# A change to a kernel

A Trainium2 kernel in Tile. Each change is traced through the code before it is run; then its result is given, and at the end why.

## The inputs

From the reference program:

~~~python
D_MODEL = 1024
BATCH = 1
SEQ = 512
DEPTH = 2
DEC_BATCH = 8
DEC_SEQ = 4
PAST_LEN = 2048
PAGE_SIZE = 128
N_MIXERS = 2
N_DELTA_LAYERS = (DEPTH + 1) // 2
N_SWA_LAYERS = DEPTH // 2
DN_QK_HEADS = 8
DN_V_HEADS = 16
DN_V_PER_QK = DN_V_HEADS // DN_QK_HEADS
DN_HEAD_K = 128
DN_HEAD_V = 128
DN_KEY_DIM = DN_QK_HEADS * DN_HEAD_K
DN_VAL_DIM = DN_V_HEADS * DN_HEAD_V
DN_CONV_DIM = 2 * DN_KEY_DIM + DN_VAL_DIM
DN_CONV = 4
DN_CHUNK = 64
DN_IN_DIM = DN_CONV_DIM + DN_VAL_DIM + 2 * DN_V_HEADS
SWA_HEADS = 16
SWA_KV_HEADS = 4
SWA_GROUPS = SWA_HEADS // SWA_KV_HEADS
SWA_HEAD_DIM = 64
SWA_QKV_DIM = (SWA_HEADS + 2 * SWA_KV_HEADS) * SWA_HEAD_DIM
SWA_SCALE = SWA_HEAD_DIM ** -0.5
WINDOW = 128
D_FF = -(-8 * D_MODEL // (3 * 256)) * 256
RMS_EPS = 1e-6
L2_EPS = 1e-6
kernel_name = "hybrid_gdn_swa_sink_alibi_step"
_drawn_inputs = setup_inputs
def setup_inputs(seed: int = 0) -> dict:
    key = jax.random.key(seed)
    ks = jax.random.split(key, 26)
    f32 = jnp.float32
    nrm = lambda k, shape, scale: jax.random.normal(k, shape, f32) * scale
    NA, NB = N_DELTA_LAYERS, N_SWA_LAYERS
    cache_rows = min(WINDOW, PAST_LEN)
    dt = jnp.exp(jax.random.uniform(ks[13], (NA, DN_V_HEADS), f32, math.log(1e-3), math.log(1e-1)))
    return {
        "x_prompt": nrm(ks[0], (BATCH, SEQ, D_MODEL), 1.0),
        "x_sample": nrm(ks[1], (DEC_BATCH, DEC_SEQ, D_MODEL), 1.0),
        "state_conv": nrm(ks[2], (NA, DEC_BATCH, DN_CONV - 1, DN_CONV_DIM), 1.0),
        "state_delta": nrm(ks[3], (NA, DEC_BATCH, DN_V_HEADS, DN_HEAD_K, DN_HEAD_V), 0.5),
        "cache_k": nrm(ks[4], (NB, DEC_BATCH, cache_rows, SWA_KV_HEADS, SWA_HEAD_DIM), 1.0),
        "cache_v": nrm(ks[5], (NB, DEC_BATCH, cache_rows, SWA_KV_HEADS, SWA_HEAD_DIM), 1.0),
        "norm_mix": 1.0 + nrm(ks[6], (DEPTH, D_MODEL), 0.05),
        "norm_ffn": 1.0 + nrm(ks[7], (DEPTH, D_MODEL), 0.05),
        "norm_final": 1.0 + nrm(ks[8], (D_MODEL,), 0.05),
        "dn_w_in": nrm(ks[9], (NA, D_MODEL, DN_IN_DIM), D_MODEL ** -0.5),
        "dn_conv_w": nrm(ks[10], (NA, DN_CONV, DN_CONV_DIM), DN_CONV ** -0.5),
        "dn_a_log": jnp.log(jax.random.uniform(ks[11], (NA, DN_V_HEADS), f32, 1.0, 16.0)),
        "dn_dt_bias": dt + jnp.log(-jnp.expm1(-dt)),
        "dn_norm_w": 1.0 + nrm(ks[12], (NA, DN_HEAD_V), 0.05),
        "dn_w_out": nrm(ks[14], (NA, DN_VAL_DIM, D_MODEL), DN_VAL_DIM ** -0.5),
        "swa_w_qkv": nrm(ks[15], (NB, D_MODEL, SWA_QKV_DIM), D_MODEL ** -0.5),
        "swa_b_qkv": nrm(ks[16], (NB, SWA_QKV_DIM), 0.02),
        "swa_sinks": nrm(ks[17], (NB, SWA_HEADS), 1.0),
        "swa_w_o": nrm(ks[18], (NB, SWA_HEADS * SWA_HEAD_DIM, D_MODEL), (SWA_HEADS * SWA_HEAD_DIM) ** -0.5),
        "swa_b_o": nrm(ks[19], (NB, D_MODEL), 0.02),
        "ffn_w_gu": nrm(ks[20], (DEPTH, D_MODEL, 2 * D_FF), D_MODEL ** -0.5),
        "ffn_w_down": nrm(ks[21], (DEPTH, D_FF, D_MODEL), D_FF ** -0.5),
    }
def setup_inputs(seed=0):
    import zlib
    import numpy as np
    out = dict(_drawn_inputs(seed))
    spreads = {}
    factors = {'swa_b_qkv': 2.82, 'swa_sinks': 3.278, 'swa_b_o': 3.445}
    for name, (base, spread) in spreads.items():
        noise = np.random.default_rng([zlib.crc32(name.encode()), seed]).standard_normal(out[name].shape)
        drawn = base * np.exp(spread * noise) if base else spread * noise
        out[name] = __import__('jax').numpy.asarray(drawn.astype(out[name].dtype))
    for name, factor in factors.items():
        out[name] = (out[name] * factor).astype(out[name].dtype)
    return out
~~~

## The kernel

This version passes the check below. Parts that the changes do not touch are left out, as marked.

~~~python
from contextlib import ExitStack
import numpy as np
import concourse.bass as bass
import concourse.tile as tile
from concourse import mybir
from concourse._compat import with_exitstack
F32 = mybir.dt.float32
F32R = mybir.dt.float32r
BF16 = mybir.dt.bfloat16
AF = mybir.ActivationFunctionType
ALU = mybir.AluOpType
P = 128
SEQ = 512
NB = 8
NT = 4
TOK = SEQ + NB * NT
CUT = 256
HALVES = ((0, CUT), (CUT, TOK))
DM = 1024
KD = DM // P
DFF = 2816
KF = DFF // P
NCH = SEQ // P
CONVW = 3 + SEQ + NB * (3 + NT)
YW = CONVW - 3
YS = 3 + SEQ
EPS = 1e-6
PREB = 2
SGB = 2
VBB = 7
KQB = 3
ACC, PT = 2, 2
QB = 6
WRAW, WHI = 3, 3
PLAN = ("ba kq0 rn gt t0 p0 kq1 v0 s0 m0 t1 p1 c0 v1 kq2 z0 o0 s1 m1 t2 "
        "p2 c1 v2 kq3 z1 o1 s2 m2 t3 c2 v3 p3 z2 z3 o2 s3 m3 c3 wa wb o3")
PLAN_A = "kv q0 q3 a0 q1 a1 q2 a3 q5 q4 a2 s0 q6 q7 a7 s1 a6 a4 a5 w0 w1"
NEG = -1.0e30
def _layout(fields):
    out, off = {}, 0
    for name, n in fields:
        out[name] = (off, n)
        off += n
    return out, off
PAR, PAR_N = _layout([
    ("norm", 40), ("taps", 128), ("dnw", 1), ("bqkv", 12), ("bo", 8),
    ("sink", 16), ("sinks", 4), ("alog", 68), ("dtb", 68),
])
KON, KON_N = _layout([
    ("ident", 128), ("delta", 8), ("selba", 32), ("selS", 32), ("selJ", 2), ("partk", 1), ("partu", 1), ("slopes", 4),
])
KG, KG_N = _layout([
    ("maskp", 256), ("masks", 256), ("utri", 128), ("utris", 128), ("onesb", 128), ("sel", 5),
])
KA, KA_N = _layout([("rel", 256), ("rels", 160)])
def hw(f):
    return HALVES[f][1] - HALVES[f][0]
def hc(f):
    return slice(*HALVES[f])
SLOPES = [float(np.float32(2.0 ** (-8.0 * (i + 1) / 16))) for i in range(16)]
@with_exitstack
def kernel_body(
    ctx: ExitStack,
    tc: tile.TileContext,
    xT, par_d, kon_d, kg_d, ka_d, sconv, sdelta, ckT_d, cv_d,
    w_in, w_ba, w_out, w_qkv, w_o, w_gu, w_dn,
    yT, cs_out, sp_out, ss_out, kT_out, vT_out,
):
    nc = tc.nc
    PS = bass.MemoryType.PSUM
    PE, DVE, ACT, POOL = nc.tensor, nc.vector, nc.scalar, nc.gpsimd
    cpool = ctx.enter_context(tc.tile_pool(name="cpool", bufs=1))
    wpool = ctx.enter_context(tc.tile_pool(name="wpool", bufs=2))
    hpool = ctx.enter_context(tc.tile_pool(name="hpool", bufs=1))
    tpool = ctx.enter_context(tc.tile_pool(name="tpool", bufs=2))
    pools = {}
    def psum_pools(stack, **bufs):
        for tag, n in bufs.items():
            pools[tag] = stack.enter_context(tc.tile_pool(name=f"ps_{tag}", bufs=n, space=PS))
    dpool = ctx.enter_context(tc.tile_pool(name="dpool", bufs=2, space=bass.MemoryType.DRAM))
    def bank(tag, name):
        return pools[tag].tile([P, 512], F32, tag=tag, name=name)
    def tmp(tag, name):
        return tpool.tile([P, CONVW + 5], F32, tag=tag, name=name, bufs=3 if tag == "y" else PREB)
    par = cpool.tile([P, PAR_N], F32, name="par")
    kon = cpool.tile([P, KON_N], F32, name="kon")
    ones = cpool.tile([P, P], F32, name="ones")
    DVE.memset(ones, 1.0)
    mhalf = cpool.tile([P, 17], F32, name="mhalf")
    DVE.memset(mhalf, -0.5)
    ACT.activation(cpool.tile([P, 1], F32, name="warm"), ones[:, 0:1], AF.Exp)
    nc.sync.dma_start(par, par_d)
    def pc(name, i=0, n=1):
        o = PAR[name][0]
        return par[:, o + i:o + i + n]
    def kc(name):
        o, w = KON[name]
        return kon[:, o:o + w]
    ident = kc("ident")
    def load_w(src, n, name):
        raw = wpool.tile([P, 512], F32, tag="wraw", name=f"wr_{name}", bufs=WRAW)
        nc.sync.dma_start(raw[:, :n], src)
        return raw
    def split_w(raw, o, n, name):
        hi = wpool.tile([P, 512], F32R, tag="whi", name=f"wh_{name}", bufs=WHI)
        ACT.copy(hi[:, :n], raw[:, o:o + n])
        lo = wpool.tile([P, 512], F32R, tag="wlo", name=f"wl_{name}", bufs=WHI)
        DVE.tensor_tensor(lo[:, :n], raw[:, o:o + n], hi[:, :n], ALU.subtract)
        return hi, lo
    fillers = []
    def dense(src, name, rhs, cuts, m=P, kouter=False, early=None, tag="acc"):
        total = sum(cuts)
        ps = [bank(tag, f"{name}_p{f}") for f in range(2)]
        pieces, k = [], 0
        for ci, nk in enumerate(cuts):
            for j0 in range(0, nk, 4):
                nj = min(4, nk - j0)
                raw = None if early else load_w(src[:, (k + j0) * m:(k + j0 + nj) * m], nj * m, f"{name}_{ci}_{j0}")
                pieces.append((k + j0, nj, raw, 0, f"{name}_{ci}_{j0}"))
            k += nk
        def run(f, k0, nj, hi, lo, only=None):
            for j in range(nj) if only is None else (only,):
                xh, xl = rhs(k0 + j)
                if fillers and j % 2 == 0:
                    fillers.pop(0)()
                sl = slice(j * m, (j + 1) * m)
                for wi, (wt, xt) in enumerate(((hi, xh), (hi, xl), (lo, xh))):
                    PE.matmul(
                        ps[f][:m, :hw(f)], lhsT=wt[:, sl], rhs=xt[:, hc(f)],
                        start=(k0 + j == 0 and wi == 0), stop=(k0 + j == total - 1 and wi == 2),
                    )
        def split(p):
            if early is not None:
                return early.pop(0)
            k0, nj, raw, o, nm = p
            return (k0, nj, *split_w(raw, o, nj * m, nm))
        if len(pieces) <= 2 and not kouter:
            pieces = [split(p) for p in pieces]
            for f in range(2):
                for p in pieces:
                    run(f, *p)
        else:
            for p in pieces:
                p = split(p)
                for j in range(p[1]):
                    for f in range(2):
                        run(f, *p, j)
        return ps
    def halves(ps, *aps):
        for f in range(2):
            yield (ps[f][:, :hw(f)], *(ap[:, hc(f)] for ap in aps))
    h_hi, h_lo = {}, {}
    st = {}
    def norm_sq(idx, kt, xt):
        if kt == 0:
            st["ss"] = (tmp("y", "ss0")[:, :TOK] if idx == 0 else ss1) if idx < 2 else npool.tile([P, TOK], F32, tag="ss", name=f"ss{idx}")
            ACT.activation(st["ss"], xt, AF.Square)
        else:
            sq = tmp("pre", f"sq{idx}_{kt}")
            ACT.activation(sq[:, :TOK], xt, AF.Square)
            DVE.tensor_tensor(st["ss"], st["ss"], sq[:, :TOK], ALU.add)
    def norm_split(idx, kt, xt):
        hi = hpool.tile([P, TOK], F32R, tag=f"hh{kt}", name=f"hh{idx}_{kt}")
        lo = hpool.tile([P, TOK], F32R, tag=f"hl{kt}", name=f"hl{idx}_{kt}")
        nw = pc("norm", idx * 8 + kt)
        ACT.activation(hi, xt, AF.Identity, scale=nw)
        DVE.scalar_tensor_tensor(lo, xt, nw, hi, ALU.mult, ALU.subtract)
        h_hi[kt], h_lo[kt] = hi, lo
    def norm_feed(idx, kt, xt):
        norm_split(idx, kt, xt)
        norm_sq(idx, kt, xt)
    def rsqrt_col(out, v, n):
        POOL.tensor_tensor(out, v, mhalf[:, :n], ALU.pow)
    def rstd_rows(sums, idx, pool, ctag, rtag, dg, r=None, fs=(0, 1)):
        cols = [(f, a + min(o, hw(f) - P), min(P, hw(f) - o)) for f in fs for a in (HALVES[f][0],) for o in range(0, hw(f), P)]
        n = len(cols)
        pcol = bank(ctag, f"nps{idx}_{fs[0]}")
        for j, s in enumerate(sums):
            for i in range(n):
                o = cols[i][1]
                PE.matmul(pcol[:, i:i + 1], lhsT=s[:, o:o + P], rhs=ones[:, 0:1],
                          start=i + j == 0, stop=i == n - 1 and j == len(sums) - 1)
        v = pool.tile([P, n], F32, tag="nv", name=f"nv{idx}_{fs[0]}")
        DVE.tensor_scalar(v, pcol[:, 0:n], 1.0 / DM, EPS, ALU.mult, ALU.add)
        y = pool.tile([P, n], F32, tag="ny", name=f"ny{idx}_{fs[0]}")
        rsqrt_col(y, v, n)
        DVE.tensor_tensor(dg[:, :n], ident.unsqueeze(1).to_broadcast([P, n, P]),
                          y.unsqueeze(2).to_broadcast([P, n, P]), ALU.mult)
        for f in fs:
            pr = bank(rtag, f"npr{idx}_{f}")
            for i, (g, o, w) in enumerate(cols):
                if g == f:
                    o += P - w - HALVES[f][0]
                    PE.matmul(pr[:, o:o + w], lhsT=ones, rhs=dg[:, i, P - w:], start=True, stop=True)
            if r is None:
                return pr[:, :hw(f)]
            ACT.copy(r[:, hc(f)], pr[:, :hw(f)])
        return r
    def norm_rstd(idx, ctag="pt", rtag="sc"):
        dg = npool.tile([P, 6, P], F32, tag="ndg", name=f"ndg{idx}")
        r = npool.tile([P, TOK], F32, tag="rstd", name=f"rstd{idx}")
        return rstd_rows([st["ss"]], idx, npool, ctag, rtag, dg, r)
    def hrhs(k):
        return h_hi[k], h_lo[k]
    ogsc = dpool.tile([KD, P, TOK], F32, tag="ogsc", name="ogsc", bufs=1)
    nc.scalar.dma_start(kon, kon_d)
    with ExitStack() as gctx:
        psum_pools(gctx, acc=3, t=2, c=2, v=1)
        with tc.tile_pool(name="x0", bufs=1) as npool:
            xs = []
            raw = load_w(w_ba, KD * 32, "wba")
            w_ba0 = [(4 * i, 4, *split_w(raw, i * P, P, f"wba{i}")) for i in range(2)]
            for kt in range(KD):
                xt = npool.tile([P, TOK], F32, name=f"x0_{kt}")
                (nc.sync if kt % 2 == 0 else nc.scalar).dma_start(xt, xT[:, kt, :])
                xs.append(xt)
                norm_split(0, kt, xt)
            for kt in range(KD):
                norm_sq(0, kt, xs[kt])
        def renorm(tiles, rstd0):
            for kt, hn in enumerate(tiles):
                (nc.sync if kt % 2 else nc.scalar).dma_start(hn, xT[:, kt, :])
                (DVE if kt % 2 else POOL).tensor_tensor(hn, hn, rstd0, ALU.mult)
            for kt, hn in enumerate(tiles):
                hi = hpool.tile([P, TOK], F32R, tag=f"hh{kt}", name=f"hh0n_{kt}")
                lo = hpool.tile([P, TOK], F32R, tag=f"hl{kt}", name=f"hl0n_{kt}")
                ACT.mul(hi, hn, pc("norm", kt))
                DVE.scalar_tensor_tensor(lo, hn, pc("norm", kt), hi, ALU.mult, ALU.subtract)
                h_hi[kt], h_lo[kt] = hi, lo
        xsc = [dpool.tile([KD, P, TOK], F32, tag=f"xsc{i}", name=f"xsc{i}", bufs=1) for i in range(3)]
        def w_out_pass(i, ops):
            k0, n = ((0, 8), (8, 4), (12, 4))[i]
            for m in range(KD):
                xt = tmp("y", f"xr{i}_{m}")[:, :TOK]
                nc.sync.dma_start(xt, xsc[i - 1][m] if i else xT[:, m, :])
                ps = dense(w_out[m][:, k0 * P:(k0 + n) * P], f"wo{i}_{m}", lambda k: ops[k], [n])
                for p, xi in halves(ps, xt):
                    DVE.tensor_tensor(xi, p, xi, ALU.add)
                nc.sync.dma_start(xsc[i][m], xt)
                if i == 2:
                    norm_feed(1, m, xt)
        def w_out_first():
            ops = []
            for kt in range(KD):
                og = tmp("y", f"ogl{kt}")[:, :TOK]
                nc.sync.dma_start(og, ogsc[kt])
                hi = hpool.tile([P, TOK], F32R, tag=f"hh{kt}", name=f"oh{kt}")
                lo = hpool.tile([P, TOK], F32R, tag=f"hl{kt}", name=f"ol{kt}")
                ACT.copy(hi, og)
                DVE.tensor_tensor(lo, og, hi, ALU.subtract)
                ops.append((hi, lo))
            w_out_pass(0, ops)
        ops, ss1 = gdn(gctx, tc, locals())
        w_out_pass(2, ops)
    npool = ctx.enter_context(tc.tile_pool(name="npool", bufs=1))
    xpool = ctx.enter_context(tc.tile_pool(name="xpool", bufs=1))
    x = [xpool.tile([P, TOK], F32, name=f"x{kt}") for kt in range(KD)]
    def ffn(layer, nidx):
        with ExitStack() as fctx:
            psum_pools(fctx, sc=2, pt=1, acc=5)
            apool = fctx.enter_context(tc.tile_pool(name=f"apool{layer}", bufs=1))
# ... lines 262 to 266 left out
            for i in range(KF):
# ... lines 268 to 278 left out
                hi = apool.tile([P, TOK], F32R, name=f"ah{layer}_{i}")
                lo = apool.tile([P, TOK], F32R, name=f"al{layer}_{i}")
# ... lines 281 to 294 left out
    def finish(src, ah, al):
        m = KD - 1
        wh, wl = [], []
        for i, k in enumerate(range(0, KF, 4)):
            n = min(4, KF - k) * P
            raw = load_w(src[:, k * P:k * P + n], n, f"wdl{i}")
            wh.append(hpool.tile([P, TOK], F32R, tag=f"hh{i}", name=f"wdlh{i}"))
            wl.append(hpool.tile([P, TOK], F32R, tag=f"hl{i}", name=f"wdll{i}"))
# ... lines 303 to 305 left out
        for f in range(2):
# ... lines 307 to 312 left out
            with tc.high_priority():
# ... lines 314 to 316 left out
                dg = npool.tile([P, 6, P], F32, tag="ndg", name=f"ndg4_{f}")
# ... lines 318 to 334 left out
def gdn(ctx, tc, env):
# ... lines 336 to 342 left out
    c1 = ctx.enter_context(tc.tile_pool(name="g1", bufs=1))
    maskp = c1.tile([P, 256], BF16, name="maskp")
    masks = c1.tile([P, 256], BF16, name="masks")
    sel = c1.tile([68, 5], F32R, name="sel")
    identr = c1.tile([P, P], BF16, name="identr")
    dnw = c1.tile([P, 1], F32, name="dnw")
    DVE.tensor_scalar(dnw, pc("dnw"), 0.5, None, ALU.mult)
    delta = kc("delta")
    N = 68
    col = {}
    def newcol(name, n=N):
        col[name] = c1.tile([P, n], F32, name=f"c_{name}")
        return col[name]
    p2 = ctx.enter_context(tc.tile_pool(name="g2", bufs=2))
    D2 = [dpool.tile([16, 4, 2, 16, 32], F32, name=f"D2{t}", bufs=1) for t in "nt"]
    def big(tag, name, bufs, dt=F32, rows=P):
        return p2.tile([rows, 1024], dt, tag=tag, name=name, bufs=bufs)
    rstd0 = env["rstd_rows"](
        [env["st"]["ss"]], 0, p2, "v", "t", big("sub", "ndg0", 3).rearrange("p (a b) -> p a b", b=P)[:, :6],
        p2.tile([P, TOK], F32, tag="z", name="rstd0", bufs=4))
    def proj_ba():
        ps = dense(w_ba, "wba", hrhs, [8], m=32, kouter=True, early=env["w_ba0"])
        baT = p2.tile([P, TOK], F32, tag="z", name="baT", bufs=4)[:32]
        for p, o in halves(ps, baT):
            ACT.copy(o, p[:32])
        return baT
    def gates(baT):
        kg = p2.tile([P, 16, P], F32, tag="BA", name="kg", bufs=4).rearrange("p a b -> p (a b)")
        nc.scalar.dma_start(kg[:, :KG_N], kg_d)
        def kgc(name):
            o, w = KG[name]
            return kg[:, o:o + w]
        packs = []
        def small(n):
            if not packs or packs[-1][1] + n > 512:
                t = p2.tile([P, 4, P], F32, tag="Vb", name=f"gk{len(packs)}", bufs=VBB)
                packs.append([t.rearrange("p a b -> p (a b)"), 0])
            t, o = packs[-1]
            packs[-1][1] = o + n
            return t[:, o:o + n]
# ... lines 383 to 396 left out
        X = small(2 * N)
# ... lines 398 to 413 left out
        DVE.tensor_tensor(s, s, u, ALU.mult)
        s2 = small(2 * N)
        DVE.tensor_tensor(s2, s, s, ALU.mult)
        pl = small(2 * N)
        DVE.tensor_scalar(pl, s2, 1.0 / 15, None, ALU.mult)
        for d in (13, 11, 9, 7, 5, 3):
            DVE.scalar_tensor_tensor(pl, pl, 1.0 / d, s2, ALU.add, ALU.mult)
        DVE.scalar_tensor_tensor(pl, pl, 1.0, s, ALU.add, ALU.mult)
        DVE.tensor_scalar(X, X, 0.0, None, ALU.max)
# ... lines 423 to 441 left out
        G = newcol("G")
        DVE.tensor_copy(G, gp[:, 0:N])
        GL = small(N)
# ... lines 445 to 457 left out
    def conv_silu(m, slot, cso, scst, emit, r=None):
        ps = dense(w_in[m], f"win{m}", hrhs, [8])
        pre = tmp("pre", f"pre{m}")
# ... lines 461 to 478 left out
        def srows(t):
            return t[:, YS:CONVW].rearrange("p (b t) -> p b t", t=3 + NT)[:, :, :NT]
        return emit(th, y, srows(th), srows(y))
    def sil(out, th, y):
        DVE.scalar_tensor_tensor(out, th, 1.0, y, ALU.add, ALU.mult)
    def hv(t):
        return t.rearrange("p (h c) -> p h c", h=4)
    class Grp:
        pass
    def open_group(g):
        q = Grp()
        q.g = g
        q.cso = p2.tile([P, 8, 27], F32, tag="cso", name=f"cso{g}", bufs=2)
        q.scst = p2.tile([P, 8, 24], F32, tag="scst", name=f"scst{g}", bufs=2)
        nc.sync.dma_start(q.scst, sconv[:, 8 * g:8 * g + 8])
        return q
    def proj_kq(q):
        g = q.g
        kq = p2.tile([P, 2, NCH, 2, P], F32, tag="KQ", name=f"KQ{g}", bufs=KQB)
        q.KQ = [kq[:, 0], kq[:, 1]]
        q.O = kq
        q.KQS = p2.tile([P, 2, P], F32, tag="KQS", name=f"KQS{g}")
# ... lines 501 to 503 left out
                def emit(th, y, ths, ys, j=j, kind=kind):
                    sil(q.KQ[j][:, :, kind, :], th[:, :SEQ].rearrange("p (n c) -> p n c", n=NCH),
                        y[:, :SEQ].rearrange("p (n c) -> p n c", n=NCH))
                    for i in range(2):
                        sil(kqsv[:, kind, 2 * j + i], ths, ys)
                conv_silu((8 if kind == 0 else 0) + 2 * g + j, 2 * kind + j, q.cso, q.scst, emit,
                          rstd0 if g == 0 else None)
    def tphase(q):
        g, KQ, KQS = q.g, q.KQ, q.KQS
        ssk = p2.tile([P, 9], F32, tag="ssk", name=f"ssk{g}")
        ssq = q.ssq = p2.tile([P, 9], F32, tag="ssq", name=f"ssq{g}", bufs=3)
        q.Kt = big("Kt", f"Kt{g}", 2).rearrange("p (j n c) -> p j n c", j=2, n=NCH)
        for j in range(2):
            for kind in range(2):
# ... lines 518 to 520 left out
                for n in range(NCH):
                    junk = p2.tile([P, P], BF16, tag="junk", bufs=1, name=f"jk{g}_{j}_{kind}_{n}")
# ... lines 523 to 527 left out
        q.KtS = p2.tile([P, P], F32, tag="KtS", name=f"KtS{g}", bufs=1)
        for kind in range(2):
            PE.transpose(pt[:, kind * P:(kind + 1) * P], KQS[:, kind, :], ident)
        for kind in range(2):
            junk = p2.tile([P, P], BF16, tag="junk", bufs=1, name=f"jks{g}_{kind}")
# ... lines 533 to 537 left out
        rk = p2.tile([P, 9], F32, tag="rk", name=f"rk{g}")
        lk = p2.tile([P, 9], F32, tag="lk", name=f"lk{g}")
        ACT.activation(lk, ssk, AF.Ln)
        ACT.activation(rk, lk, AF.Exp, scale=-0.5)
        def pcol(name):
            return col[name][:, 0:64].rearrange("p (n h) -> p n h", h=16)[:, :, 4 * g:4 * g + 4]
        def bc(t, j):
            return t[:, 4 * j:4 * j + 4].unsqueeze(2).to_broadcast([P, NCH, 2])
        cbk = q.cbk = p2.tile([P, 17], F32, tag="cbk", name=f"cbk{g}")
        ckd = q.ckd = p2.tile([P, 17], F32, tag="ckd", name=f"ckd{g}")
        R = p2.tile([P, 34], F32, tag="R", name=f"R{g}", bufs=1)
# ... lines 549 to 555 left out
        Rh = p2.tile([P, 34], F32R, tag="Rh", name=f"Rh{g}", bufs=1)
        DVE.tensor_copy(Rh, R)
        RR = p2.tile([P, 68], F32, tag="RR", name=f"RR{g}", bufs=1)
        RRv = RR[:, 0:64].rearrange("p (n l r) -> p n l r", n=NCH, l=2)
        def v8(t):
            return t[:, 0:32].rearrange("p (n r) -> p n r", n=NCH)
# ... lines 562 to 578 left out
        D1 = dpool.tile([16, 4, 32, 32], F32, tag="D1", name=f"D1_{g}")
        for hf in range(2):
            ba = p2.tile([P, 2, 4, 2, P], F32, tag="BA", name=f"BA{g}_{hf}", bufs=4)
            q.BA.append(ba)
            for n2 in range(2):
                n = 2 * hf + n2
# ... lines 585 to 588 left out
                for j in range(2):
# ... lines 590 to 594 left out
                    for i in range(2):
                        h = 2 * j + i
                        e = p2.tile([P, 256], F32, tag="E", name=f"E{g}_{n}_{h}", bufs=2)
                        cc = n * 16 + 4 * g + h
                        ACT.activation(e, pe[:, i * 256:(i + 1) * 256], AF.Exp, bias=col["nG"][:, cc:cc + 1])
                        DVE.scalar_tensor_tensor(ba[:, n2, h].rearrange("p a b -> p (a b)"),
                                                 gr[:, j * 256:(j + 1) * 256], rk[:, j * 4 + n:j * 4 + n + 1], e,
                                                 ALU.mult, ALU.mult)
            for b in range(4):
                bs = slice(32 * b, 32 * b + 32)
                nc.sync.dma_start(
                    D1[8 * hf:8 * hf + 8, b].rearrange("u s c -> s u c"),
                    ba[bs, :, :, 0, bs].rearrange("p n h c -> p (n h) c"),
                )
        pes = bank("t", f"pes{g}")
# ... lines 610 to 613 left out
        es = p2.tile([P, 256], F32, tag="E", name=f"Es{g}", bufs=2)
        ACT.activation(es, pes[:, 0:256], AF.Exp, bias=col["nG"][:, 64 + g:65 + g])
        BAs = q.BAs = p2.tile([P, 2, P], F32, tag="BAs", name=f"BAs{g}")
        DVE.scalar_tensor_tensor(BAs.rearrange("p a b -> p (a b)"), pes[:, 256:512], rk[:, 8:9], es, ALU.mult, ALU.mult)
        LT = q.LT = p2.tile([P, 2, 16, 16], F32, tag="LT", name=f"LT{g}", bufs=1)
# ... lines 619 to 624 left out
        TU = q.TU = big("sub", f"TU{g}", 3).rearrange("p (u c) -> p u c", c=64)
        POOL.memset(TU[0:64], 0.0)
        for j in range(15):
            r_, w = 15 - j, j + 1
            tt = p2.tile([P, 64], F32, tag="subt", name=f"subt{g}_{j}", bufs=1)
# ... lines 630 to 639 left out
        q.DT = p2.tile([P, 16, 32], F32, tag="DT", name=f"DT{g}", bufs=1)
# ... lines 641 to 644 left out
        MT = p2.tile([P, P], F32, tag="s128", name=f"MT{g}", bufs=3)
# ... lines 646 to 648 left out
        Mn = p2.tile([P, P], F32, tag="s128", name=f"Mn{g}", bufs=3)
# ... lines 650 to 652 left out
        M1 = p2.tile([P, P], F32, tag="s128", name=f"M1{g}", bufs=3)
# ... lines 654 to 656 left out
        q.TTs = p2.tile([P, P], F32, tag="TTs", name=f"TTs{g}")
# ... lines 658 to 660 left out
    def merge(q):
# ... lines 662 to 668 left out
        V = q.LT.rearrange("p a b c -> p (a b c)").rearrange("p (u c) -> p u c", c=32)
# ... lines 670 to 685 left out
        for hf in range(2):
            ba = q.BA[hf]
            us = [(n2, h, 8 * hf + 4 * n2 + h) for n2 in range(2) for h in range(4)]
            W1 = q.LT[:, hf].rearrange("p (u a) c -> p u (a c)", a=2)
            pw = bank("v", f"pw{g}_{hf}")
            for i, (n2, h, u_) in enumerate(us):
                c = slice(i * 32, i * 32 + 32)
                PE.matmul(pw[32:64, c], lhsT=ba[0:32, n2, h, 0, 32:64], rhs=TU[0:32, u_, 0:32], start=True, stop=True)
                PE.matmul(pw[96:128, c], lhsT=ba[64:96, n2, h, 0, 96:128], rhs=TU[64:96, u_, 0:32], start=True, stop=True)
            for r in (32, 96):
                ACT.mul(W1[r:r + 32].rearrange("p h c -> p (h c)"), pw[r:r + 32, 0:256], -1.0)
# ... lines 697 to 702 left out
            def v8c(t):
                return t.rearrange("p (n h c) -> p n h c", n=2, h=4)
            ACT.copy(ba[0:32, :, :, 0, 32:64], v8c(py[0:32, 0:256]))
            ACT.copy(TU[32:64, 8 * hf:8 * hf + 8, 0:32], py[32:64, 0:256].rearrange("p (u c) -> p u c", u=8))
            ACT.copy(ba[64:96, :, :, 0, 96:128], v8c(py[64:96, 0:256]))
            pw2 = bank("v", f"pw2{g}_{hf}")
            for i, (n2, h, u_) in enumerate(us):
                c = slice(i * 64, i * 64 + 64)
                PE.matmul(pw2[64:128, c], lhsT=ba[0:64, n2, h, 0, 64:128], rhs=TU[0:64, u_, :], start=True, stop=True)
            W2 = p2.tile([P, 8, 64], F32, tag="un", name=f"W2{g}_{hf}", bufs=1)
            ACT.mul(W2[64:128].rearrange("p h c -> p (h c)"), pw2[64:128, 0:512], -1.0)
            py2 = bank("v", f"py2{g}_{hf}")
            for i, (n2, h, u_) in enumerate(us):
                c = slice(i * 64, i * 64 + 64)
                PE.matmul(py2[0:64, c], lhsT=W2[64:128, i, :], rhs=ba[64:128, n2, h, 0, 64:128], start=True, stop=True)
            ACT.copy(ba[0:64, :, :, 0, 64:128], v8c(py2[0:64, 0:512]))
    def proj_v(q):
        g = q.g
        q.Vb = [p2.tile([P, 4, P], F32, tag="Vb", name=f"Vb{g}_{n}", bufs=VBB) for n in range(NCH)]
        q.VS = p2.tile([P, 4, NB, NT], F32, tag="VS", name=f"VS{g}")
        for h in range(4):
            def emit(th, y, ths, ys):
                sil(q.VS[:, h], ths, ys)
                sil(y[:, :SEQ], th[:, :SEQ], y[:, :SEQ])
                return y
            VT = conv_silu(16 + 4 * g + h, 4 + h, q.cso, q.scst, emit)
# ... lines 729 to 735 left out
    def chain(q):
        g, KQ = q.g, q.KQ
        S = p2.tile([P, 4, P], F32, tag="S", name=f"S{g}", bufs=1)
        def outputs(n, un):
            Of = q.O[:, :, n].rearrange("p j i c -> p j (i c)")
            po = bank("c", f"po{g}_{n}")
            for h in range(4):
                PE.matmul(po[:, h * P:(h + 1) * P], lhsT=q.BA[n // 2][:, n % 2, h, 1, :], rhs=un[:, h], start=True, stop=True)
            pov = po.rearrange("p (j c) -> p j c", j=2)
            if n > 0:
                DVE.tensor_tensor(Of, pov, Of, ALU.add)
            else:
                ACT.copy(Of, pov)
        for n in range(NCH):
            V = q.Vb[n]
            Kd = p2.tile([P, 4, P], F32, tag="Kd", name=f"Kd{g}_{n}", bufs=1)
# ... lines 752 to 771 left out
            un = p2.tile([P, 4, P], F32, tag="un", name=f"un{g}_{n}", bufs=1)
# ... lines 773 to 785 left out
    def by_two(ap, d):
        return ap.rearrange("p (h d j) c -> p d h (j c)", h=4, d=4)[:, d]
    def load_states(q, d, why):
        S = p2.tile([P, 8, P], F32, tag="Sg", name=f"Sg{why}{q.g}_{d}", bufs=SGB)
        nc.sync.dma_start(S.rearrange("p (h j) c -> p h (j c)", h=4), by_two(sdelta[q.g], d))
        return S
    def states(q):
        g, KQS = q.g, q.KQS
        Sg = {}
        kqp = p2.tile([P, 3, 2, P], BF16, tag="kqp", name=f"kqp{g}", bufs=1)
        rem = p2.tile([P, 2, P], F32, tag="ksT", name=f"kqr{g}", bufs=1)
# ... lines 797 to 802 left out
        def product(i):
# ... lines 804 to 807 left out
            def go():
                if i // 8 == 0 and i % 2 == 0:
                    S = Sg[d]
                    r1 = p2.tile([P, 8, P], F32, tag="sub", name=f"r1{g}_{i}", bufs=3)
                    r2 = p2.tile([P, 8, P], BF16, tag="r2", name=f"r2{g}_{i}", bufs=1)
# ... lines 813 to 822 left out
    def parts(name, rows, part, work, out, g):
        dr = dpool.tile([32, 4, P], F32, tag=name, name=f"{name}d{g}")
        nc.sync.dma_start(dr.rearrange("m h c -> h m c"), rows)
        rep, hi = work[:, :512], work[:, 512:]
        for d in range(4):
            nc.sync.dma_start(rep[32 * d:32 * d + 32], dr[8 * d:8 * d + 8].rearrange("m h c -> m (h c)")
                              .unsqueeze(0).to_broadcast([4, 8, 512]))
        ACT.copy(hi.bitcast(F32R), rep)
        DVE.scalar_tensor_tensor(out, hi, kc(part), rep, ALU.mult, ALU.subtract)
        return out
    def sample(q):
# ... lines 834 to 836 left out
        ksT = p2.tile([P, 256], F32, tag="ksT", name=f"ksT{g}", bufs=1)
# ... lines 838 to 847 left out
        rs = p2.tile([P, P], F32, tag="s128", name=f"rs{g}", bufs=3)
        ACT.mul(rs, pk2[:, 0:P], col["bh"][:, 64 + g:65 + g])
        DVE.scalar_tensor_tensor(rs, pk2[:, P:2 * P], q.cbk[:, 16:17], rs, ALU.mult, ALU.add)
        Os = q.Os = p2.tile([P, P], F32, tag="Os", name=f"Os{g}", bufs=1)
# ... lines 852 to 854 left out
        us = p2.tile([P, P], F32, tag="s128", name=f"us{g}", bufs=3)
# ... lines 856 to 859 left out
        us2 = p2.tile([P, P], F32, tag="s128", name=f"us2{g}", bufs=3)
        ACT.mul(us2, us, q.ckd[:, 16:17])
        work = big("sub", f"wk{g}", 3)
        kp = parts("ks", q.KtS, "partk", work, p2.tile([P, 512], F32R, tag="Kd", name=f"kp{g}", bufs=1), g)
        up = parts("us", us2, "partu", work, p2.tile([P, 512], F32R, tag="un", name=f"up{g}", bufs=1), g)
# ... lines 865 to 867 left out
        for d in range(4):
            rows = slice(32 * d, 32 * d + 32)
            S = load_states(q, d, "s")
# ... lines 871 to 881 left out
    def proj_z(q):
        g = q.g
        q.z = []
        if g == 2:
            spare.append(p2.tile([P, 2 * P * 8], F32, tag="KQ", name="zk", bufs=KQB))
        for h in range(4):
# ... lines 888 to 891 left out
            else:
                z = p2.tile([P, TOK], F32, tag="z", name=f"z{g}_{h}", bufs=4)
# ... lines 894 to 897 left out
    def out(q):
        g = q.g
        if g < 3:
            sso = p2.tile([P, 17], F32, tag="sso", name=f"sso{g}")
            for n in range(NCH):
                for h in range(4):
                    junk = p2.tile([P, P], BF16, tag="junk", bufs=1, name=f"jo{g}_{n}_{h}")
                    ACT.activation(junk, q.O[:, h // 2, n, h % 2], AF.Square, accum_out=sso[:, n * 4 + h:n * 4 + h + 1])
            junk = p2.tile([P, P], BF16, tag="junk", bufs=1, name=f"jos{g}")
# ... lines 907 to 912 left out
            ro = p2.tile([P, 17], F32, tag="ro", name=f"ro{g}")
# ... lines 914 to 917 left out
            oTs = p2.tile([P, P], F32, tag="s128", name=f"oTs{g}", bufs=3)
            ACT.copy(oTs, pTs[:, 0:P])
            for h in range(4):
                pT = bank("c", f"pT{g}_{h}")
                for n in range(NCH):
                    O = q.O[:, h // 2, n, h % 2]
# ... lines 924 to 928 left out
        else:
            sso = p2.tile([P, 17], F32, tag="sso", name=f"sso{g}")
            ro = p2.tile([P, 17], F32, tag="ro", name=f"ro{g}")
            junk = p2.tile([P, P], BF16, tag="junk", bufs=1, name=f"jos{g}")
# ... lines 933 to 938 left out
            oTs = p2.tile([P, P], F32, tag="s128", name=f"oTs{g}", bufs=3)
# ... lines 940 to 942 left out
            for n in range(NCH):
                c4, cols = slice(4 * n, 4 * n + 4), slice(n * P, (n + 1) * P)
                for h in range(4):
                    junk = p2.tile([P, P], BF16, tag="junk", bufs=1, name=f"jo{g}_{n}_{h}")
# ... lines 947 to 952 left out
                for h in range(4):
                    O = q.O[:, h // 2, n, h % 2]
# ... lines 955 to 964 left out
        for tag, n in (("KQ", KQB), ("BA", 4), ("BA", 4)):
            t = p2.tile([P, 2 * P * 8], F32R, tag=tag, name=f"og{g}_{len(places)}", bufs=n)
# ... lines 967 to 976 left out
    def renormed():
        tiles = []
        for i in range(2):
            t = p2.tile([P, 16, P], F32, tag="BA", name=f"xn{i}", bufs=4).rearrange("p a b -> p (a b)")
            tiles += [t[:, k * TOK:(k + 1) * TOK] for k in range(3)]
        env["renorm"](tiles + [p2.tile([P, TOK], F32, tag="z", name=f"xnz{i}", bufs=4) for i in range(2)], rstd0)
    steps = {"kq": proj_kq, "t": tphase, "v": proj_v, "p": states, "s": sample, "m": merge, "c": chain, "z": proj_z, "o": out}
    groups = {}
    for step in PLAN.split():
        if step == "ba":
            baT = proj_ba()
        elif step == "rn":
            renormed()
        elif step == "gt":
            gates(baT)
        elif step == "wa":
            env["w_out_first"]()
        elif step == "wb":
            env["w_out_pass"](1, groups[2].ops)
        else:
# ... lines 997 to 1000 left out
    return groups[3].ops, p2.tile([P, TOK], F32, tag="z", name="ss1", bufs=4)
def attention(tc, env):
# ... lines 1003 to 1008 left out
    with ExitStack() as ctx:
        env["psum_pools"](ctx, acc=ACC, sc=2, pt=PT, po=1, sp=1)
        c1 = ctx.enter_context(tc.tile_pool(name="a1", bufs=1))
        p2 = ctx.enter_context(tc.tile_pool(name="a2", bufs=2))
        rstd = env["norm_rstd"](2, "po", "pt")
        ka = c1.tile([P, KA_N], F32, name="ka")
        nc.sync.dma_start(ka, ka_d)
        biass = c1.tile([P, 4, 160], F32, name="biass")
        for kv in range(4):
            DVE.tensor_scalar(biass[:, kv], ka[:, 256:416], kc("slopes")[:, kv:kv + 1], None, ALU.mult)
        kT = c1.tile([P, 2, TOK], F32, name="kT")
        kh = c1.tile([P, 2, 2, SEQ], F32R, name="kh")
        kl = c1.tile([P, 2, 2, SEQ], F32R, name="kl")
        for c in range(2):
            POOL.memset(kl[64 * c:64 * c + 64, 1 - c].bitcast(F32).rearrange("p a s -> p (a s)"), 0.0)
        bqs = c1.tile([P, 8], F32, name="bqs")
        DVE.tensor_scalar(bqs, pc("bqkv", 0, 8), 0.125, None, ALU.mult)
        vt = c1.tile([P, 5, 256], F32, name="vt")
        qd = c1.tile([P, 2, 2, NB, 4, NT], F32, name="qd")
        POOL.memset(qd.rearrange("p a c b g t -> p (a c b g t)"), 0.0)
        ops = {}
        def operand(qi):
            if qi not in ops:
                if qi < 4:
                    ops[qi] = [c1.tile([P, TOK], F32R, name=f"ao{r}{qi}") for r in "hl"]
                else:
                    ops[qi] = [hpool.tile([P, TOK], F32R, tag=f"h{r}{qi}", name=f"ao{r}{qi}") for r in "hl"]
            return ops[qi]
        def proj(m, out, scale=None, tag="acc"):
            ps = dense(w_qkv[m], f"wqkv{m}", hrhs, [8], tag=tag)
            t = tmp("pre", f"qkv{m}")[:, :TOK]
            for p, o, r in halves(ps, t, rstd):
                DVE.tensor_tensor(o, p, r, ALU.mult)
            if scale is None:
                DVE.tensor_scalar(out, t, pc("bqkv", m), None, ALU.add)
            else:
                ACT.activation(out, t, AF.Identity, bias=bqs[:, m:m + 1], scale=scale)
        q_ = {}
        def upper(t, name):
            hi = p2.tile([P, SEQ], F32R, tag="hi", name=f"hi{name}", bufs=1)
            ACT.copy(hi, t)
            return hi
        def spread(out, t, d):
            (nc.sync if d else nc.scalar).dma_start(out.bitcast(F32), t.bitcast(F32))
# ... lines 1053 to 1074 left out
        def proj_q(qi):
            a, g = qi // 4, qi % 4
            q = p2.tile([P, TOK], F32, tag="q", name=f"q{qi}")
            proj(qi, q, 0.125)
            qp = q_[qi] = p2.tile([P, 2, SEQ], F32R, tag="qp", name=f"qp{qi}", bufs=QB)
# ... lines 1080 to 1087 left out
        def prompt(qi):
            a, g = qi // 4, qi % 4
            q = q_[qi]
            bias = p2.tile([P, 2, 256], F32, tag="bias", name=f"bias{qi}")
            for c in range(2):
                DVE.tensor_scalar(bias[:, c], ka[:, 0:256], SLOPES[(2 * a + c) * 4 + g], None, ALU.mult)
            s = p2.tile([P, 2, NCH, 256], F32, tag="s", name=f"s{qi}")
            mx = p2.tile([P, 2, NCH], F32, tag="mx", name=f"mx{qi}")
            es = p2.tile([P, 2, NCH], F32, tag="es", name=f"es{qi}")
            sm = p2.tile([P, 2, NCH], F32, tag="sm", name=f"sm{qi}")
# ... lines 1098 to 1124 left out
            for n in range(NCH):
                ptp = bank("pt", f"ptp{qi}_{n}")
                pT = p2.tile([P, 2, 256], F32, tag="pT", name=f"pT{qi}_{n}")
# ... lines 1128 to 1142 left out
        def sample(a):
            ckT = p2.tile([P, NB, P], F32, tag="ckT", name=f"ckT{a}", bufs=1)
            nc.sync.dma_start(ckT, ckT_d[:, a])
            cv = p2.tile([P, NB, P], F32, tag="cv", name=f"cv{a}", bufs=1)
# ... lines 1147 to 1153 left out
            sT = p2.tile([P, 2 * P], F32, tag="sT", name=f"sT{a}", bufs=1)
# ... lines 1155 to 1160 left out
            ss = p2.tile([P, 2, 160], F32, tag="ssm", name=f"ssm{a}", bufs=1)
            m1 = p2.tile([P, 2], F32, tag="m1", name=f"m1{a}")
            m2 = p2.tile([P, 2], F32, tag="m2", name=f"m2{a}")
            for c in range(2):
                kv = 2 * a + c
                m1c, m2c = m1[:, c:c + 1], m2[:, c:c + 1]
                DVE.tensor_tensor_reduce(ss[:, c, 0:P], up[:, cols[c]], biass[:, kv, 0:P], 1.0, pc("sinks", kv),
                                         ALU.add, ALU.max, m1c)
                DVE.tensor_tensor_reduce(ss[:, c, P:160], lo[:, 32 * c:32 * c + 32], biass[:, kv, P:160], 1.0, m1c,
                                         ALU.add, ALU.max, m2c)
            e1 = p2.tile([P, 2], F32, tag="e1", name=f"e1{a}")
            DVE.tensor_tensor(e1, pc("sinks", 2 * a, 2), m2, ALU.subtract)
            DVE.tensor_scalar(m2, m2, -1.0, None, ALU.mult)
            ACT.activation(e1, e1, AF.Exp)
            l1 = p2.tile([P, 2], F32, tag="l1", name=f"l1{a}")
            for c in range(2):
                ACT.activation(ss[:, c], ss[:, c], AF.Exp, bias=m2[:, c:c + 1], accum_out=l1[:, c:c + 1])
            DVE.tensor_tensor(l1, l1, e1, ALU.add)
            DVE.reciprocal(l1, l1)
# ... lines 1180 to 1185 left out
            pTs = p2.tile([P, 2 * P], F32, tag="pTs", name=f"pTs{a}", bufs=1)
            pTn = p2.tile([32, 2 * P], F32, tag="pTn", name=f"pTn{a}", bufs=1)
# ... lines 1188 to 1198 left out
            os_ = p2.tile([P, NB, 4, NT], F32, tag="os", name=f"os{a}")
# ... lines 1200 to 1226 left out
def _constants():
# ... lines 1228 to 1266 left out
    kk = np.arange(32)
    rn = tq[:, None] - (kk % NT)[None]
    rn = np.where((bq[:, None] == (kk // NT)[None]) & (rn >= 0), -rn, NEG)
    c["rels"] = np.concatenate([rc, rn], 1)
    def pack(fields, n):
        out = np.zeros((P, n), np.float32)
        for name, (o, w) in fields.items():
            out[:, o:o + w] = c[name]
        return out
    return pack(KON, KON_N), pack(KG, KG_N), pack(KA, KA_N)
def _pack(a):
    A = {k: np.asarray(v) for k, v in a.items()}
# ... lines 1279 to 1283 left out
    def put(name, v):
        o, w = PAR[name]
        par[:, o:o + w] = v
# ... lines 1287 to 1299 left out
    def cols68(v):
        pr = np.broadcast_to(np.tile(v, NCH), (P, 64))
        sm = np.repeat(v.reshape(4, 4).T, 32, axis=0)
        return np.concatenate([pr, sm], 1)
# ... lines 1304 to 1312 left out
    def wt(w):
        k, n = w.shape
        return w.reshape(k // P, P, n // P, P).transpose(2, 1, 0, 3).reshape(n // P, P, k)
# ... lines 1316 to 1324 left out
def _slots():
    return [m for g in range(4) for m in
            [8 + 2 * g, 9 + 2 * g, 2 * g, 2 * g + 1] + [16 + 4 * g + h for h in range(4)]]
def _head_perm():
    p = []
    for a in range(2):
        for g in range(4):
            for c in range(2):
                h = (2 * a + c) * 4 + g
                p.append(np.arange(h * 64, h * 64 + 64))
    return np.concatenate(p)
_ORDER = ["xT", "par", "kon", "kg", "ka", "sconv", "sdelta", "ckT", "cv",
          "w_in", "w_ba", "w_out", "w_qkv", "w_o", "w_gu", "w_dn"]
_OUT = [("yT", (P, KD, TOK)), ("cs", (P, 32, 27)), ("sp", (16, P, P)), ("ss", (4, P, 32, P)),
# ... lines 1339 to 1347 left out
    def kv(t):
        t = t.reshape(2, 64, 2, P + 32).transpose(3, 2, 0, 1).reshape(P + 32, 4, 64)
        return t[:P].reshape(1, 1, P, 4, 64), t[P:].reshape(1, NB, NT, 4, 64)
# ... lines 1351 to 1354 left out
def kernel(**inputs):
# ... lines 1356 to 1360 left out
    for name in _ORDER:
        a = packed[name]
        arrays[f"in_{name}"] = a
        args.append(nc.dram_tensor(f"in_{name}", a.shape, mybir.dt.from_np(a.dtype), kind="ExternalInput").ap())
    for name, shape in _OUT:
        args.append(nc.dram_tensor(f"out_{name}", shape, F32, kind="ExternalOutput").ap())
# ... lines 1367 to 1372 left out
~~~

## The check

Each version is built for the chip and then run in the instruction-level simulator with its race detector on. The run must end, and the outputs must be finite and agree with the reference within bounds. A version can fail by a data race, a semaphore race, a deadlock, NaN or inf, wrong values, a read of memory that it has not written, or a refusal by the build. The simulator fills memory that was never written with NaN and refuses most reads of bytes that still belong to an earlier tile. Tile gives a tile its slot at its first write; tiles of one tag take their slots in the order in which the code first writes them, while other ready work may be reordered; a deadlock over slots is found when the kernel is built.

## Change 1, to the kernel above

~~~diff
--- before.py
+++ after.py
@@ -32,8 +32,8 @@
 ACC, PT = 2, 2
 QB = 6
 WRAW, WHI = 3, 3
-PLAN = ("ba kq0 rn gt t0 p0 kq1 v0 s0 m0 t1 p1 c0 v1 kq2 z0 o0 s1 m1 t2 "
-        "p2 c1 v2 kq3 z1 o1 s2 m2 t3 c2 v3 p3 z2 z3 o2 s3 m3 c3 wa wb o3")
+PLAN = ("ba kq0 rn gt t0 p0 kq1 v0 s0 m0 t1 p1 c0 m1 kq2 z0 v1 s1 o0 t2 "
+        "p2 c1 m2 kq3 z1 v2 s2 o1 t3 p3 c2 m3 v3 z2 z3 s3 o2 c3 wa wb o3")
 PLAN_A = "kv q0 q3 a0 q1 a1 q2 a3 q5 q4 a2 s0 q6 q7 a7 s1 a6 a4 a5 w0 w1"
 NEG = -1.0e30
 def _layout(fields):
~~~

### Trace

1. The diff has one hunk, the `PLAN` string. No tile, shape or `bufs` count changes.
 - `m1`, `m2`, `m3` move to directly after `c0`, `c1`, `c2`, ahead of `s1`, `s2`, `s3`.
 - `v1` and `v2` move behind `kq2 z0` and `kq3 z1`.
 - `s1`, `s2`, `s3` now precede `o0`, `o1`, `o2`.
 - `p3` moves ahead of `c2`.
 - Tags used across these steps include `cso`, `scst`, `KQS`, `Vb`, `VS`, `KQ`, `BA`, `sub`, `LT`, `DT`, `un`, `Kd`, `ksT`, `KtS`, `ssq`, `s128`, `Os`, `junk`, and the PSUM tags `t=2, c=2, v=1`.

2. Does `v1` after `kq2` starve `cso` (`bufs=2`)? Group 2 takes the slot of `cso0`, whose last user is `v0`, much earlier. `cso1` stays open through `v1`, which precedes `kq3`. `scst` follows the same pattern. This closes.

3. `Vb`, `bufs=VBB` = 7, four tiles per group. `v1` follows `c0`, `v2` follows `c1`, `v3` follows `c2`, and each `v` precedes its own `c`. `VS` is written at `v1`, ahead of `s1`. This closes.

4. `KQ`, three slots: `KQ0`, `KQ1`, `KQ2`, then `KQ3` after `o0`, `zk`, first written in `z3`, after `o1`, and an `og` tile each in `o2` and `o3`. `BA`, four slots: `t2` follows `c0` and `t3` follows `c1`, and the last `BA` tiles come in `out` after `c2`. Both close.

5. Does merging before sampling destroy a sample input? `merge` works on `q.LT`, `q.TU` and `q.BA`; the printed `sample` lines use `q.cbk`, `q.ckd`, `q.KtS` and `us2`. The omitted lines of both are not guessed at. `W2` (tag `un`, one slot) now follows the `un` tiles of `c0` and precedes `up1`; these uses are successive. `TU` is freed earlier, which relieves `sub`.

6. Fillers: `dense` pops one at even `j`, so a two-piece dense pops 2 halves × 2 pieces × 2 = 8. Between `p1` and `s1` there are `kq2 z0 v1`, 12 calls if each projects four tiles, as before. `p3` now has `v3 z2 z3` rather than `z2 z3`. The pop count does not fall. The Sg and r1 uses remain ahead of the sample step as far as printed.

7. Single-slot `KtS`: written in `t`, read by `parts("ks", q.KtS, ...)` in `s`. `s1` precedes `t2` and `s2` precedes `t3`. `LT` and `DT` likewise end in a merge before the next `t`. `ssq` has three slots: `t3` follows `o0`. These close.

8. `Os` differs: `Os = q.Os = p2.tile([P, P], F32, tag="Os", name=f"Os{g}", bufs=1)`. It is stored on `q`, so it outlives `sample`; the use after `sample` is the sample branch of `out`, where `oTs` is taken from `pTs` (the lines feeding `pTs` are left out). Before the change the sequence was `s0 o0 s1 o1 s2 o2 s3 o3`: one live `Os` at a time. Now it is `s0 s1 o0 s2 o1 s3 o2 o3`: two live.

9. Hand run: `s0` takes the only slot. `s1` reaches the first write of `Os1`, which needs the release of `Os0`, which waits for the reads in `o0`, now written after `s1`. Can `o0` be scheduled past the blocked write? Its data come from `c0`, `z0` and `s0`, not from `s1`, so no data edge forbids it.

10. The tag queues tie them, though. `s1` first writes `rs1`, `us1`, `us2` of `s128` and its banks before `oTs0` and `pTs` of `o0` may claim theirs. Any `s1` bank whose contents feed `Os1` cannot be released while `Os1` has no slot. With `c=2, t=2, v=1`, one or two such banks stop the later banks of their tag, `pTs` among them if it shares the tag; then `Os0` is never released. The tags of those banks sit in the omitted lines of `sample` and `out`, so the cycle is strongly indicated, not fully printed.

11. Could `Os1` overwrite `Os0` instead? No: Tile holds the slot until all accessors are done, so corruption or a race is not the outcome. The same crossing recurs at `s2`/`o1` and `s3`/`o2`.

12. Weighing: every other lifetime traced above still fits its slots. The one-slot `Os` is asked to hold two groups, with release behind the allocation in code order. The forecast is a slot deadlock found at build; it passes only if the scheduler can carry `o0` past the blocked sample step through free banks.

Verdict before the run: it deadlocks (chance of passing: 24 in 100).

### Result

The version deadlocked.

~~~text
DeadlockException: Deadlock detected!
Tile Sgs1_2_4159 (needed by I-4160, InstDMACopy from kernel.py::790) is waiting for a slot of tag 'Sg' of pool 'g2' (bufs=2); all of that tag's slots are held by Sgs1_0_4125, Sgs1_1_4142.
Tile Kd1_0_4581 (needed by I-4582, InstActivation from kernel.py::753) is waiting for a slot of tag 'Kd' of pool 'g2' (bufs=1); all of that tag's slots are held by kp1_4104.
Tile pre6_5365 (needed by I-5366, InstMemset from kernel.py::462) is waiting for a slot of tag 'pre' of pool 'tpool' (bufs=2); all of that tag's slots are held by pre14_5151, pre15_5258.
Tile Os1_4092 (needed by I-4093, InstActivation from kernel.py::852) is waiting for a slot of tag 'Os' of pool 'g2' (bufs=1); all of that tag's slots are held by Os0_1821.
Tile KQ3_5059 (needed by I-5165, InstTensorScalarPtr from kernel.py::483) is waiting for a slot of tag 'KQ' of pool 'g2' (bufs=3); all of that tag's slots are held by KQ0_276, KQ1_1023, KQ2_3022.
Tile pSs1_0_0_4127 (needed by I-4128, InstMatmult from kernel.py::874) is waiting for a slot of tag 'c' of pool 'ps_c' (bufs=2); all of that tag's slots are held by pk21_4085, pos1_4098.
Tile wh_wz1_0_0_4_5499 (needed by I-5500, InstTensorCopy from kernel.py::106) is waiting for a slot of tag 'whi' of pool 'wpool' (bufs=3); all of that tag's slots are held by wh_win7_0_0_5388, wh_win7_0_4_5392, wh_wz1_0_0_0_5495.
Tile wr_wz1_2_0_0_5627 (needed by I-5628, InstDMACopy from kernel.py::102) is waiting for a slot of tag 'wraw' of pool 'wpool' (bufs=3); all of that tag's slots are held by wr_wz1_0_0_4_5493, wr_wz1_1_0_0_5559, wr_wz1_1_0_4_5561.
Tile win7_p1_5383 (needed by I-5439, InstMatmult from kernel.py::128) is waiting for a slot of tag 'acc' of pool 'ps_acc' (bufs=3); all of that tag's slots are held by win6_p0_5275, win6_p1_5276, win7_p0_5382.
Tile LT3_6523 (needed by I-6526, InstMemset from kernel.py::623) is waiting for a slot of tag 'LT' of pool 'g2' (bufs=1); all of that tag's slots are held by LT2_4486.
[cut]
~~~

## Trying a fix

Steps 8 to 10 found it: `Os1_4092` waits for `Os0_1821`, while `pk21_4085` and `pos1_4098` fill `c`, which `pT` of `o0` needs. The message, cut, shows no independent cycle. Each `o` must precede the next `s`; a second `Os` slot would cost unproven SBUF space.

~~~diff
--- before.py
+++ after.py
@@ -33,6 +33,6 @@
 QB = 6
 WRAW, WHI = 3, 3
-PLAN = ("ba kq0 rn gt t0 p0 kq1 v0 s0 m0 t1 p1 c0 m1 kq2 z0 v1 s1 o0 t2 "
-        "p2 c1 m2 kq3 z1 v2 s2 o1 t3 p3 c2 m3 v3 z2 z3 s3 o2 c3 wa wb o3")
+PLAN = ("ba kq0 rn gt t0 p0 kq1 v0 s0 m0 t1 p1 c0 m1 kq2 z0 v1 o0 s1 t2 "
+        "p2 c1 m2 kq3 z1 v2 o1 s2 t3 p3 c2 m3 v3 z2 z3 o2 s3 c3 wa wb o3")
 PLAN_A = "kv q0 q3 a0 q1 a1 q2 a3 q5 q4 a2 s0 q6 q7 a7 s1 a6 a4 a5 w0 w1"
 NEG = -1.0e30
~~~

The three swaps restore one live `Os`: each group's `out` claims its `c` banks and reads `Os` before the next `sample` writes. The early merges, later `v1` and `v2`, and early `p3` stay. No buffer is added, so space is unchanged. The remaining risk is a fault hidden behind the deadlock, in left-out lines of `merge` or `sample` that depend on their old order. The printed lifetimes of `sub`, `un`, `ksT`, `cso` and `KQ` close, so a pass is likely. Chance of passing: 85 in 100.

The patched version passed the check.

The pass confirms that the deadlock is cured: restoring the three `o`-before-`s` pairs is enough, and the moved `m`, `v` and `p3` steps fit their slots; the patched version was not run on a chip. It gives up only the change's early `s1`, `s2` and `s3`. The forecast's claim that `out` reads `Os` rests on left-out lines. A second `Os` slot was not tested.

## Why change 1 failed

A tile stored on a group with `bufs=1` keeps its slot until its last reader is done, so that reader has to be able to run before the next group's first write. The rule comes from the stated slot rules: data independence alone does not let the reader overtake when it, or work it depends on, needs a slot of a tag that the blocked step's tiles hold or must take first, because tiles of one tag are first written in code order. The original plan was protected by `o0 s1`, `o1 s2` and `o2 s3`.

On a chip. The build stops while the instructions are being ordered, so no program exists and nothing reaches a chip.

The trace in hindsight. The forecast was right. Step 8 decided it, and the plan recounts to its two live `Os` at all three crossings.

Step 10 left open which banks close the cycle. The message settles it in part: both `c` banks were held by `sample`. Whether `pTs` uses `c` is still unprinted, though `pT` is printed as `c`; that the read of `Os0` waits for a `c` bank is therefore inferred.

Step 8's reader of `Os` rests on left-out lines of `out`, and step 6's 12 calls assume four per step. The pass of the patched version bears out the closing lifetimes of steps 2 to 4 and 7, with `o` back ahead of `s`.

To carry over. When a step plan is reordered, list the tiles stored on a group object and check that each one's last reader is written before the first write of the tile that needs its slot, which with `bufs=1` is the next group's. Where it is not, check whether the order of a shared tag, in PSUM or SBUF, stops that reader from overtaking.
